# A change to a kernel

A Trainium2 kernel in Tile for eight cores. Each change is traced through the code before it is run; then its result is given, and at the end why.

## The inputs

From the reference program:

~~~python
D_MODEL = 1024
BATCH = 1
SEQ = 256
DEPTH = 2
CHUNK = 64
Q_BLOCK = 128
SSD_HEADS = 16
SSD_HEAD_DIM = 64
SSD_INNER = SSD_HEADS * SSD_HEAD_DIM
SSD_GROUPS = 2
SSD_STATE = 128
SSD_CONV = 4
SSD_CONV_DIM = SSD_INNER + 2 * SSD_GROUPS * SSD_STATE
SB_HEADS = 8
SB_HEAD_DIM = 64
SB_WIDTH = SB_HEADS * SB_HEAD_DIM
MLA_HEADS = 8
MLA_Q_RANK = 256
MLA_KV_RANK = 128
MLA_NOPE = 64
MLA_ROPE = 32
MLA_V = 64
ROPE_THETA = 10000.0
FOX_HEADS = 8
FOX_HEAD_DIM = 64
FOX_WIDTH = FOX_HEADS * FOX_HEAD_DIM
EVEN_IN = SSD_INNER + SSD_CONV_DIM + SSD_HEADS + 3 * SB_WIDTH
EVEN_OUT = SSD_INNER + SB_WIDTH
ODD_IN = MLA_Q_RANK + MLA_KV_RANK + MLA_ROPE + 3 * FOX_WIDTH + FOX_HEADS
ODD_OUT = MLA_HEADS * MLA_V + FOX_WIDTH
MOE_GROUPS = 4
MOE_EXPERTS_PER_GROUP = 4
MOE_EXPERTS = MOE_GROUPS * MOE_EXPERTS_PER_GROUP
MOE_TOP_K = 2
MOE_FF = 256
DEEPNORM_ALPHA = (2.0 * DEPTH) ** 0.25
DEEPNORM_BETA = (8.0 * DEPTH) ** -0.25
LN_EPS = 1e-5
RMS_EPS = 1e-6
N_EVEN = (DEPTH + 1) // 2
~~~

The reference program's inputs, by name, type and shape, before any split over the cores:

~~~text
x: bfloat16 [1, 256, 1024]
ev_w_in: bfloat16 [1, 1024, 4112]
ev_conv_w: bfloat16 [1, 4, 1536]
ev_conv_b: bfloat16 [1, 1536]
ev_dt_bias: bfloat16 [1, 16]
ev_a_log: bfloat16 [1, 16]
ev_d_skip: bfloat16 [1, 16]
ev_norm_g: bfloat16 [1, 1024]
ev_w_out: bfloat16 [1, 1536, 1024]
od_w_in: bfloat16 [1, 1024, 1960]
od_q_norm_g: bfloat16 [1, 256]
od_w_q_up: bfloat16 [1, 256, 768]
od_kv_norm_g: bfloat16 [1, 128]
od_w_kv_up: bfloat16 [1, 128, 1024]
od_f_bias: bfloat16 [1, 8]
od_w_out: bfloat16 [1, 1024, 1024]
ln1_g: bfloat16 [2, 1024]
ln1_b: bfloat16 [2, 1024]
ln2_g: bfloat16 [2, 1024]
ln2_b: bfloat16 [2, 1024]
moe_w_group: bfloat16 [2, 1024, 4]
moe_b_group: bfloat16 [2, 4]
moe_w_expert: bfloat16 [2, 1024, 16]
moe_b_expert: bfloat16 [2, 16]
moe_w_gate: bfloat16 [2, 16, 1024, 256]
moe_w_up: bfloat16 [2, 16, 1024, 256]
moe_w_down: bfloat16 [2, 16, 256, 1024]
~~~

## The kernel

This version passes the check below.

~~~python
import math
import ml_dtypes
import numpy as np
from concourse import mybir, bass
AF = mybir.ActivationFunctionType
ALU = mybir.AluOpType
AX = mybir.AxisListType
BF = mybir.dt.bfloat16
F32 = mybir.dt.float32
RG = [list(range(8))]
NEG = -1.0e30
ALPHA = 4.0 ** 0.25
DBG = None
def input_shard_spec():
    c = ("core_a", "core_b", "hbm")
    return {
        "moe_w_gate": (None, c, None, None),
        "moe_w_up": (None, c, None, None),
        "moe_w_down": (None, c, None, None),
        "od_w_q_up": (None, None, c),
        "od_w_kv_up": (None, None, c),
    }
def _consts():
    sel = np.zeros((8, 61, 16), np.float32)
    for r in range(8):
        for ct, j in enumerate((r, 8 + r // 4, 10 + r // 4)):
            for k in range(4):
                sel[r, k * 12 + j, ct * 5 + k] = 1.0
            sel[r, 48 + j, ct * 5 + 4] = 1.0
        sel[r, 60, 15] = 1.0
    selg = np.zeros((8, 16, 2, 128), np.float32)
    for r in range(8):
        selg[r, 2 * r, 0] = selg[r, 2 * r + 1, 1] = 1.0
    inv = 10000.0 ** (-(np.arange(0, 32, 2, dtype=np.float32) / 32.0))
    ang = np.arange(256, dtype=np.float32)[None, :] * inv[:, None].astype(np.float32)
    cos, sin = np.cos(ang), np.sin(ang)
    rope = np.concatenate([cos, cos, -sin, sin], 0)
    return sel.astype(ml_dtypes.bfloat16), selg.astype(ml_dtypes.bfloat16), rope.astype(np.float32)
def kernel(tc, ins, outs):
    nc = tc.nc
    V, S, G, T = nc.vector, nc.scalar, nc.gpsimd, nc.tensor
    out = outs[0]
    sel_np, selg_np, rope_np = _consts()
    MSC = 1.0 / math.sqrt(96.0)
    d_sel, d_selg = nc.inline_tensor(sel_np, name="cst_s"), nc.inline_tensor(selg_np, name="cst_g")
    d_rope = nc.inline_tensor(rope_np, name="cst_r")
    ET = mybir.EngineType
    NOSYNC = mybir.DependencyInfo(mybir.DependencyClass.NoSync, mybir.DependencyReason.DATA)
    SYNC = mybir.DependencyInfo(mybir.DependencyClass.Sync, mybir.DependencyReason.DATA)
    def dep(a, b, info=NOSYNC):
        tc.add_manual_dep(a.ins, b.ins.name, info, reason="order")
    phase = {"pre": None, "acts": []}
    def act_set(name):
        p = S.preload_act_table_set(name)
        for a in phase["acts"]:
            dep(p, a)
        phase["pre"], phase["acts"] = p, []
    def A(o, i, func, **kw):
        r = S.activation(o, i, func, **kw)
        if phase["pre"] is not None:
            dep(r, phase["pre"])
        phase["acts"].append(r)
        return r
    opened = {}
    def mm(o, l, r, start, stop):
        q0, n = o.base_partition(), o.shape[0]
        quads = range(q0 // 32, (q0 + n + 31) // 32)
        have = opened.setdefault(o.name, {})
        first = [q for q in quads if q not in have]
        assert not first or len(first) == len(quads)
        i = T.matmul(o, lhsT=l, rhs=r, start=bool(first), stop=stop, skip_group_check=True)
        for q in quads:
            if first:
                have[q] = i
            else:
                dep(i, have[q])
        return i
    with tc.sbuf_pool(name="sb", bufs=1) as pool, tc.sbuf_pool(name="rot", bufs=2) as rot, tc.psum_pool(name="ps", bufs=7) as psp, tc.psum_pool(name="pw", bufs=1) as pwp, tc.manual_schedule(engines={ET.PE, ET.SP}):
        cnt = [0]
        def sb(shape, dt=BF, name=None):
            cnt[0] += 1
            return pool.tile(shape, dt, name=f"{name or 't'}_{cnt[0]}")
        def tmp(shape, dt, tag):
            cnt[0] += 1
            return rot.tile(shape, dt, name=f"{tag}_{cnt[0]}", tag=tag)
        def ps(shape=(128, 512), dt=F32):
            cnt[0] += 1
            return psp.tile(list(shape), dt, name=f"p_{cnt[0]}", tag="bank")
        wt = sb([128, 512], BF, "wt")
        V.memset(wt[:], 0.0)
        pwt = pwp.tile([128, 512], F32, name="pwt")
        def warm(n):
            for _ in range(n):
                T.matmul(pwt[:], lhsT=wt[:, 0:128], rhs=wt[:], start=True, stop=True, skip_group_check=True)
        warm(6)
        act_set("natural_log_exp_and_others")
        x = ins["x"][0]
        zer = sb([128, 128], BF, "zer")
        G.memset(zer[:], 0.0)
        one_b = sb([128, 128], BF, "one_b")
        G.memset(one_b[:], 1.0)
        def mask(o, src, cmp, fill, sgn):
            G.affine_select(out=o, in_=src, pattern=[[sgn, 128]], compare_op=cmp, fill=fill, base=0, channel_multiplier=-sgn)
        cb = sb([128, 768], BF, "cb")
        ident, neg_strict, neg_causal, neg_causal_r = (cb[:, 128 * i_:128 * i_ + 128] for i_ in range(4))
        TRI = cb[:, 512:768]
        mask(ident, zer[:], ALU.not_equal, 1.0, 1)
        mask(neg_strict, zer[:], ALU.is_gt, NEG, 1)
        mask(TRI[:, 0:128], one_b[:], ALU.is_ge, 0.0, 1)
        G.memset(TRI[:, 128:256], 1.0)
        msk3 = sb([128, 384], BF, "msk3")
        G.tensor_copy(msk3[:, 0:256], TRI)
        G.tensor_copy(msk3[:, 256:384], TRI[:, 0:128])
        NTRI = sb([128, 256], BF, "NTRI")
        G.memset(NTRI[:, 128:256], -1.0)
        mask(NTRI[:, 0:128], NTRI[:, 128:256], ALU.is_ge, 0.0, -1)
        mask(neg_causal_r, zer[:], ALU.is_ge, NEG, -1)
        sel2 = sb([128, 64], F32, "sel2")
        for q_ in range(2):
            for c_ in range(2):
                b_ = 64 + 32 * q_
                G.tensor_copy(sel2[b_:b_ + 32, 32 * c_:32 * c_ + 32], ident[b_:b_ + 32, b_:b_ + 32])
        neg_chunk_r = sb([128, 128], BF, "ncr")
        G.memset(neg_chunk_r[:], 0.0)
        G.memset(neg_chunk_r[0:64, 64:128], NEG)
        xt = sb([128, 2, 1024], BF, "xt")
        nc.sync.dma_start(out=xt[:, 0], in_=x[0:128])
        nc.sync.dma_start(out=xt[:, 1], in_=x[128:256])
        pid = nc.sync.partition_id()
        W = ins["ev_w_in"][0].rearrange("(k p) f -> p k f", p=128)
        wtm = sb([128, 8, 66], BF, "wtm")
        wcv = pool.tile([128, 3, 8, 128], BF, name="wcv", tag="win")
        wqk = sb([128, 8, 128], BF, "wqk")
        wz = sb([128, 8, 128], BF, "wz")
        nc.sync.dma_start(out=wqk[:, :, 0:64], in_=W[:, :, bass.ds(pid * 64 + 2576, 64)])
        nc.sync.dma_start(out=wqk[:, :, 64:128], in_=W[:, :, bass.ds(pid * 64 + 3088, 64)])
        nc.sync.dma_start(out=wtm[:, :, 64:66], in_=W[:, :, bass.ds(pid * 2 + 2560, 2)])
        nc.sync.dma_start(out=wtm[:, :, 0:64], in_=W[:, :, bass.ds(pid * 64 + 3600, 64)])
        rowv = sb([1, 48], BF, "rowv")
        v1 = sb([61, 128], BF, "v1")
        selt = sb([61, 16], BF, "selt")
        nc.sync.dma_start(out=rowv[:, 0:2], in_=ins["ev_dt_bias"][0:1, bass.ds(pid * 2, 2)])
        nc.sync.dma_start(out=rowv[:, 2:4], in_=ins["ev_a_log"][0:1, bass.ds(pid * 2, 2)])
        nc.sync.dma_start(out=wcv[:, 0], in_=W[:, :, bass.ds(pid * 128 + 1024, 128)])
        nc.sync.dma_start(out=v1[0:48, :], in_=ins["ev_conv_w"][0].rearrange("k (j p) -> (k j) p", p=128))
        nc.sync.dma_start(out=v1[48:60, :], in_=ins["ev_conv_b"][0].rearrange("(j p) -> j p", p=128))
        grp = pid // 4
        nc.sync.dma_start(out=wcv[:, 1], in_=W[:, :, bass.ds(grp * 128 + 2048, 128)])
        nc.sync.dma_start(out=v1[60:61, :], in_=ins["ev_norm_g"][0:1, bass.ds(pid * 128, 128)])
        nc.sync.dma_start(out=selt[:], in_=d_sel[bass.ds(pid, 1)].rearrange("o k m -> (o k) m"))
        nc.sync.dma_start(out=rowv[:, 4:6], in_=ins["ev_d_skip"][0:1, bass.ds(pid * 2, 2)])
        nc.sync.dma_start(out=wcv[:, 2], in_=W[:, :, bass.ds(grp * 128 + 2304, 128)])
        nc.sync.dma_start(out=wz[:], in_=W[:, :, bass.ds(pid * 128, 128)])
        wo0y = pool.tile([128, 8, 1024], BF, name="wo0y", tag="wo")
        wo0s = sb([64, 8, 1024], BF, "wo0s")
        wr = sb([128, 2, 8, 20], BF, "wr")
        br = sb([1, 2, 20], BF, "br")
        mg, mu, md = [], [], []
        for l in range(2):
            mg.append(pool.tile([128, 2, 8, 256], BF, name=f"mg{l}", tag=f"mg{l}"))
            mu.append(pool.tile([128, 2, 8, 256], BF, name=f"mu{l}", tag=f"mu{l}"))
            md.append(pool.tile([128, 2, 2, 1024], BF, name=f"md{l}", tag=f"md{l}"))
        def load_wo0():
            wo = ins["ev_w_out"][0]
            nc.sync.dma_start(out=wo0s[:], in_=wo[1024:1536].rearrange("(k p) f -> p k f", p=64))
            load_wo0y(0)
        def load_wo0y(q):
            r0, r1 = ((0, 2), (2, 4), (4, 7), (7, 8))[q]
            return nc.sync.dma_start(out=wo0y[:, r0:r1], in_=ins["ev_w_out"][0][128 * r0:128 * r1].rearrange("(k p) f -> p k f", p=128))
        def load_router(l):
            r = [nc.sync.dma_start(out=wr[:, l, :, 0:4], in_=ins["moe_w_group"][l].rearrange("(k p) e -> p k e", p=128))]
            nc.sync.dma_start(out=wr[:, l, :, 4:20], in_=ins["moe_w_expert"][l].rearrange("(k p) e -> p k e", p=128))
            nc.sync.dma_start(out=br[:, l, 0:4], in_=ins["moe_b_group"][l:l + 1, :])
            nc.sync.dma_start(out=br[:, l, 4:20], in_=ins["moe_b_expert"][l:l + 1, :])
            return r
        def load_gu(l, es=(0, 1), part=0):
            r = []
            for e in es:
                if part in (0, 1):
                    r.append(nc.sync.dma_start(out=mg[l][:, e], in_=ins["moe_w_gate"][l, e].rearrange("(k p) f -> p k f", p=128)))
                if part in (0, 2):
                    r.append(nc.sync.dma_start(out=mu[l][:, e], in_=ins["moe_w_up"][l, e].rearrange("(k p) f -> p k f", p=128)))
            return r
        def load_md(l, es=(0, 1)):
            r = []
            for e in es:
                r.append(nc.sync.dma_start(out=md[l][:, e], in_=ins["moe_w_down"][l, e].rearrange("(k p) f -> p k f", p=128)))
            return r
        v2 = sb([67, 128], BF, "v2")
        selg = sb([16, 2, 128], BF, "selg")
        def late_loads(part):
            r = []
            for n, nm in enumerate(("ln1_g", "ln1_b", "ln2_g", "ln2_b")):
                if (n < 3) == (part == 1):
                    continue
                r.append(nc.sync.dma_start(out=v2[16 * n:16 * n + 16, :], in_=ins[nm][:, :].rearrange("l (k p) -> (l k) p", p=128)))
            if part == 0:
                return r
            r.append(nc.sync.dma_start(out=v2[64:66, :], in_=ins["od_q_norm_g"][0].rearrange("(k p) -> k p", p=128)))
            r.append(nc.sync.dma_start(out=v2[66:67, :], in_=ins["od_kv_norm_g"][0].rearrange("(k p) -> k p", p=128)))
            r.append(nc.sync.dma_start(out=selg[:], in_=d_selg[bass.ds(pid, 1)].rearrange("o e j m -> (o e) j m")))
            return r
        load_wo0()
        o1024 = sb([128, 128], BF, "o1024")
        G.memset(o1024[:], 1.0 / 1024)
        o256 = sb([128, 128], BF, "o256")
        G.memset(o256[:], 1.0 / 256)
        o128 = sb([128, 128], BF, "o128")
        G.memset(o128[:], 1.0 / 128)
        eps = sb([128, 2], F32, "eps")
        G.memset(eps[:, 0:1], 1e-5)
        G.memset(eps[:, 1:2], 1e-6)
        def dbg(name, ap):
            if DBG == name:
                t = sb(list(ap.shape), BF, "dbg")
                V.tensor_copy(t[:], ap)
                n = 1
                for s_ in ap.shape[1:]:
                    n *= s_
                o = out.tensor if False else out[0]
                nc.sync.dma_start(out=o.flatten()[0:ap.shape[0] * n].rearrange("(p f) -> p f", f=n), in_=t[:])
                return True
        xT = sb([128, 8, 256], BF, "xT")
        for a in range(2):
            for h in range(2):
                p = ps([128, 4, 128], BF)
                for k in range(4):
                    T.transpose(p[:, k, :], xt[:, a, (4 * h + k) * 128:(4 * h + k + 1) * 128], ident)
                if h == 0:
                    V.tensor_copy(xT[:, 0:4, a * 128:a * 128 + 128], p[:])
                else:
                    A(xT[:, 4:8, a * 128:a * 128 + 128], p[:], AF.Copy)
        if dbg("xT", xT[:].rearrange("p k t -> p (k t)")):
            return
        xo = sb([128, 8, 32], F32, "xo")
        G.tensor_copy(xo[:], xT[:, :, bass.ds(nc.gpsimd.partition_id() * 32, 32)])
        def bt(ap):
            return ap.unsqueeze(1).to_broadcast([128, 8, 32])
        def bt4(ap):
            return ap.unsqueeze(1).to_broadcast([128, 4, 32])
        def kk(tiles, k):
            return tiles[k // 4][:, k % 4, :]
        def bk(ap, n):
            return ap.unsqueeze(2).to_broadcast([128, n, 32])
        def v3(p, lo=0):
            return p[:, lo:lo + 256].rearrange("p (k t) -> p k t", t=32)
        pqk = ps()
        for k in range(8):
            mm(pqk[:, 0:256], wqk[:, k], xT[:, k], k == 0, k == 7)
        q0 = sb([64, 256], BF, "q0")
        V.tensor_scalar(q0[:], pqk[0:64, 0:256], 0.125, None, op0=ALU.mult)
        k0 = sb([64, 256], BF, "k0")
        A(k0[:], pqk[64:128, 0:256], AF.Copy)
        pvv = ps()
        for a in range(2):
            for k in range(8):
                mm(pvv[:, 66 * a:66 * a + 66], xT[:, k, a * 128:a * 128 + 128], wtm[:, k, :], k == 0, k == 7)
        pvv3 = pvv[:, 0:132].rearrange("p (a d) -> p a d", a=2)
        pv = ps()
        mm(pv[:, 16:20], one_b[0:1, :], rowv[:, 0:4], True, True)
        hvf = sb([128, 4], F32, "hvf")
        V.tensor_copy(hvf[:], pv[:, 16:20])
        def softplus_cols(xb, shape, name):
            m = sb(shape, F32, name + "m")
            V.tensor_scalar(m[:], xb, 40.0, None, op0=ALU.min)
            A(m[:], m[:], AF.Exp)
            l = sb(shape, F32, name + "l")
            A(l[:], m[:], AF.Ln, bias=1.0)
            o = sb(shape, F32, name + "o")
            V.tensor_tensor(o[:], l[:], xb, op=ALU.max)
            return o
        pcv = [ps() for _ in range(3)]
        pad = sb([128, 4, 259], BF, "pad")
        G.memset(pad[:, :, 0:3], 0.0)
        def proj(ct):
            for k in range(8):
                mm(pcv[ct][:, 0:256], wcv[:, ct, k], xT[:, k], k == 0, k == 7)
        def zlogits(p, last):
            mm(p[:, 0:256], k0[:, 0:128], q0[:], True, False)
            mm(p[:, 0:128], ident, neg_strict, False, last)
            mm(p[:, 256:384], k0[:, 128:256], q0[:, 128:256], True, False)
            mm(p[:, 256:384], ident, neg_strict, False, last)
        pz1 = ps()
        zlogits(pz1, True)
        proj(0)
        dtb = sb([128, 2, 2], F32, "dtb")
        V.tensor_tensor(dtb[:], pvv3[:, :, 64:66], hvf[:, 0:2].unsqueeze(1).to_broadcast([128, 2, 2]), op=ALU.add)
        ea = sb([128, 2], F32, "ea")
        A(ea[:], hvf[:, 2:4], AF.Exp)
        dt = softplus_cols(dtb[:], [128, 2, 2], "dt")
        da = sb([128, 2, 2], F32, "da")
        V.scalar_tensor_tensor(da[:], dt[:], -1.0, ea[:].unsqueeze(1).to_broadcast([128, 2, 2]), op0=ALU.mult, op1=ALU.mult)
        dah = sb([128, 2, 2, 2], BF, "dah")
        V.tensor_copy(dah[:, 0], da[:])
        V.tensor_tensor(dah[:, 1], da[:], dah[:, 0], op=ALU.subtract)
        zc = pool.tile([128, 384], F32, name="zc", tag="zc")
        V.tensor_scalar(zc[:], pz1[:, 0:384], 40.0, None, op0=ALU.min)
        A(zc[:], zc[:], AF.Exp)
        lz = pool.tile([128, 384], F32, name="lz", tag="lz")
        A(lz[:], zc[:], AF.Ln, bias=1.0)
        v0 = sb([128, 2, 64], BF, "v0")
        V.tensor_copy(v0[:], pvv3[:, :, 0:64])
        spz = sb([128, 384], F32, "spz")
        V.tensor_tensor(spz[:], lz[:], pz1[:, 0:384], op=ALU.max)
        sph_ = sb([128, 2, 384], BF, "sphl")
        A(sph_[:, 0], spz[:], AF.Copy)
        sphlo = V.tensor_tensor(sph_[:, 1], spz[:], sph_[:, 0], op=ALU.subtract)
        pac = ps()
        for hl in range(2):
            mm(pac[:, 0:2], TRI[:, 0:128], dah[:, hl, 0, :], hl == 0, hl == 1)
        for hl in range(2):
            mm(pac[:, 2:4], TRI[:, 128:256], dah[:, hl, 0, :], False, False)
            mm(pac[:, 2:4], TRI[:, 0:128], dah[:, hl, 1, :], False, hl == 1)
        nac = sb([128, 2, 2], F32, "nac")
        V.tensor_scalar(nac[:].rearrange("p a h -> p (a h)"), pac[:, 0:4], -1.0, None, op0=ALU.mult)
        L = sb([128, 2, 384], BF, "L")
        pl = ps()
        for h in range(2):
            for hl in range(2):
                dab = [dah[:, hl, a, h:h + 1].to_broadcast([128, 128]) for a in range(2)]
                mm(pl[:, 256 * h:256 * h + 256], dab[0], TRI, h + hl == 0, False)
                mm(pl[:, 256 * h + 128:256 * h + 256], dab[1], TRI[:, 0:128], False, hl == 1)
        mm(pv[:, 0:16], v1[:], selt[:], False, True)
        mm(pv[0:64, 20:21], one_b[0:1, 0:64], rowv[:, 4:5], False, True)
        mm(pv[64:128, 20:21], one_b[0:1, 0:64], rowv[:, 5:6], False, True)
        cvc = sb([128, 21], F32, "cvc")
        V.tensor_copy(cvc[:, 0:16], pv[:, 0:16])
        V.tensor_copy(cvc[:, 20:21], pv[:, 20:21])
        diag = sb([128, 12, 128], BF, "diag")
        for k in range(4):
            G.tensor_scalar(diag[:, 4 + k, :], ident, cvc[:, 5 + k:6 + k], None, op0=ALU.mult)
            A(diag[:, 8 + k, :], ident, AF.Copy, scale=cvc[:, 10 + k:11 + k])
        proj(1)
        pz2 = ps()
        zlogits(pz2, False)
        for hl in range(2):
            mm(pz2[:, 0:256], NTRI[:, 0:128], sph_[:, hl, 0:256], False, False)
            mm(pz2[:, 128:256], NTRI[:, 128:256], sph_[:, hl, 256:384], False, hl == 1)
            mm(pz2[:, 256:384], NTRI[:, 0:128], sph_[:, hl, 256:384], False, hl == 1)
        chain = [sphlo]
        def then(i):
            dep(i, chain[-1])
            chain.append(i)
        Ls = []
        for h in range(2):
            seg = pool.tile([128, 384], F32, name=f"seg{h}", tag=("zc", "lz")[h])
            then(V.tensor_scalar(seg[:, 0:256], pl[:, 256 * h:256 * h + 256], nac[:, 0, h:h + 1], 0.0, op0=ALU.add, op1=ALU.min))
            then(V.tensor_scalar(seg[:, 256:384], pl[:, 256 * h + 128:256 * h + 256], nac[:, 1, h:h + 1], 0.0, op0=ALU.add, op1=ALU.min))
            Ls.append(A(L[:, h], seg[:], AF.Exp))
        then(V.tensor_copy(pad[:, 1, 3:259], pcv[1][:, 0:256]))
        xcv = sb([128, 256], F32, "xcv")
        then(V.tensor_scalar(xcv[:], pcv[0][:, 0:256], cvc[:, 3:4], None, op0=ALU.mult))
        wsb = sb([128, 384], BF, "wsb")
        wsi = A(wsb[:], pz2[:, 0:384], AF.Exp)
        dep(wsi, Ls[1])
        proj(2)
        psb = ps()
        psi = mm(psb[0:64, 0:256], v0[:, 0, :], wsb[:, 0:256], True, False)
        mm(psb[0:64, 128:256], v0[:, 1, :], wsb[:, 256:384], False, True)
        sbo = sb([64, 256], BF, "sbo")
        for k in range(3):
            if k == 1:
                then(V.tensor_copy(pad[:, 2, 3:259], pcv[2][:, 0:256]))
                then(V.tensor_copy(sbo[:], psb[0:64, 0:256]))
            then(V.scalar_tensor_tensor(xcv[:, 3 - k:256], pcv[0][:, 0:253 + k], cvc[:, k:k + 1], xcv[:, 3 - k:256], op0=ALU.mult, op1=ALU.add))
        cvi = {}
        for ct in (1, 2):
            for k in range(4):
                cvi[ct] = mm(pcv[ct][:, 256:512], diag[:, ct * 4 + k, :], pad[:, ct, k:k + 256], k == 0, k == 3)
        dep(load_wo0y(1), cvi[1], SYNC)
        late_loads(0)
        if dbg("sbo", sbo[:]):
            return
        def bcast(o, i, pat, kind, **kw):
            with tc.collective(replica_groups=RG, shared_outs=[o], sems=1) as cc:
                inc = cc.remote_dma_broadcast_einops(o, i, remote_sem=cc.sems[0], **{kind: pat}, **kw)
                cc.wait_inc(cc.sems[0], 16, acquire=[o])
        def bcasts(oi, pat, kind):
            with tc.collective(replica_groups=RG, shared_outs=[o for o, _ in oi], sems=len(oi)) as cc:
                for j, (o, i) in enumerate(oi):
                    cc.remote_dma_broadcast_einops(o, i, remote_sem=cc.sems[j], **{kind: pat})
                for j, (o, i) in enumerate(oi):
                    cc.wait_inc(cc.sems[j], 16, acquire=[o])
        sr = sb([64, 8, 32], BF, "sr")
        bcast(sr[:], sbo[:], "R p (S t) -> S p R t", "rearrange")
        act_set("silu_and_others")
        BT = sb([128, 256], BF, "BT")
        o2 = A(BT[:], pcv[1][:, 256:512], AF.Silu, bias=cvc[:, 9:10])
        CT = sb([128, 256], BF, "CT")
        o3 = A(CT[:], pcv[2][:, 256:512], AF.Silu, bias=cvc[:, 14:15])
        dep(o3, o2)
        xsT = sb([128, 256], BF, "xsT")
        o1 = A(xsT[:], xcv[:], AF.Silu, bias=cvc[:, 4:5])
        dep(o1, o3)
        pcb = ps()
        dep(load_wo0y(2), mm(pcb[:, 0:256], BT[:, 0:128], CT[:], True, True), SYNC)
        late_loads(1)
        mm(pcb[:, 256:384], BT[:, 128:256], CT[:, 128:256], True, True)
        xsd = sb([128, 2, 128], BF, "xsd")
        pt = ps([128, 2, 128], BF)
        for a in range(2):
            T.transpose(pt[:, a, :], xsT[:, a * 128:a * 128 + 128], ident)
        cbm = sb([128, 384], BF, "cbm")
        V.tensor_tensor(cbm[:], pcb[:, 0:384], msk3[:], op=ALU.mult)
        for a in range(2):
            for h in range(2):
                xdi = A(xsd[:, a, 64 * h:64 * h + 64], pt[:, a, 64 * h:64 * h + 64], AF.Copy, scale=dt[:, a, h:h + 1])
        xsf = sb([128, 256], F32, "xsf")
        dep(A(xsf[:], xcv[:], AF.Silu, bias=cvc[:, 4:5]), xdi)
        pz = ps()
        for k in range(8):
            mm(pz[:, 0:256], wz[:, k], xT[:, k], k == 0, k == 7)
        sz = sb([128, 256], F32, "sz")
        A(sz[:], pz[:, 0:256], AF.Silu)
        def pos_half(h):
            for d in range(4 * h, 4 * h + 4):
                for r in range(8):
                    mm(pos[:, 32 * d:32 * d + 32], wo0s[:, r, d * 128:d * 128 + 128], sr[:, r, :], r == 0, r == 7)
        pos = ps()
        M = sb([128, 2, 384], BF, "M")
        py = ps()
        V.tensor_tensor(M[:], L[:], cbm[:].unsqueeze(1).to_broadcast([128, 2, 384]), op=ALU.mult)
        for h in range(2):
            mm(py[64 * h:64 * h + 64, 0:256], xsd[:, 0, 64 * h:64 * h + 64], M[:, h, 0:256], True, False)
            mm(py[64 * h:64 * h + 64, 128:256], xsd[:, 1, 64 * h:64 * h + 64], M[:, h, 256:384], False, True)
        pos_half(0)
        pos_half(1)
        y2 = sb([128, 256], F32, "y2")
        V.scalar_tensor_tensor(y2[:], xsf[:], cvc[:, 20:21], py[:, 0:256], op0=ALU.mult, op1=ALU.add)
        yz = sb([128, 256], F32, "yz")
        yzi = V.tensor_tensor(yz[:], y2[:], sz[:], op=ALU.mult)
        if dbg("yz", yz[:]):
            return
        y3 = sb([128, 3, 256], BF, "y3")
        A(y3[:, 2], yz[:], AF.Square)
        y3i = V.tensor_scalar(y3[:, 0], yz[:], cvc[:, 15:16], None, op0=ALU.mult)
        V.scalar_tensor_tensor(y3[:, 1], yz[:], cvc[:, 15:16], y3[:, 0], op0=ALU.mult, op1=ALU.subtract)
        act_set("natural_log_exp_and_others")
        yr = sb([128, 3, 8, 32], BF, "yr")
        bcast(yr[:], y3[:], "R p c (S t) -> S p c R t", "rearrange")
        dep(load_wo0y(3), y3i, SYNC)
        def layer_norm(pre, gcol, bcol, name, last=False, after=None, nw=5, pxf=False):
            p, pm_ = ps(), ps()
            for h in range(2):
                st = tmp([128, 4, 2, 32], BF, f"sq{h}")
                sqi = A(st[:, :, 1, :], pre[h][:], AF.Square)
                if after is not None:
                    dep(sqi, after)
                V.tensor_copy(st[:, :, 0, :], pre[h][:])
                for k in range(4):
                    mm(p[:, 0:64], o1024[:], st[:, k].rearrange("p c t -> p (c t)"), h + k == 0, h + k == 4)
                for k in range(4):
                    mm(pm_[:, 0:32], o1024[:], st[:, k, 0, :], h + k == 0, h + k == 4)
            warm(3 if last else nw)
            m2 = tmp([128, 32], F32, "m2")
            A(m2[:], p[:, 0:32], AF.Square)
            var = tmp([128, 32], F32, "var")
            vi = V.tensor_tensor(var[:], p[:, 32:64], m2[:], op=ALU.subtract)
            A(var[:], var[:], AF.Ln, bias=eps[:, 0:1])
            rs = tmp([128, 32], F32, "rs")
            A(rs[:], var[:], AF.Exp, scale=-0.5)
            u, u3, xb, xf = ([tmp([128, 4, 32], dt_, f"{nm}{h}") for h in range(2)] for nm, dt_ in (("u", F32), ("u3", F32), ("xb", BF), ("xf", F32)))
            gv = [bk(vec[:, gcol + 4 * h:gcol + 4 * h + 4], 4) for h in range(2)]
            bv = [bk(vec[:, bcol + 4 * h:bcol + 4 * h + 4], 4) for h in range(2)]
            ui = V.tensor_tensor(u[1][:], pre[1][:], bt4(pm_[:, 0:32]), op=ALU.subtract)
            dep(vi, ui)
            dep(V.tensor_tensor(u[0][:], pre[0][:], bt4(pm_[:, 0:32]), op=ALU.subtract), vi)
            G.tensor_tensor(u[1][:], u[1][:], gv[1], op=ALU.mult)
            V.tensor_tensor(u[0][:], u[0][:], gv[0], op=ALU.mult)
            prev = None
            for o_, i_, w_, op_ in [(u3[h], u[h], bt4(rs[:]), ALU.mult) for h in range(2)] + [(xb[h], u3[h], bv[h], ALU.add) for h in range(2)]:
                cur = V.tensor_tensor(o_[:], i_[:], w_, op=op_)
                if prev is not None:
                    dep(cur, prev)
                prev = cur
            if last:
                return None, xb
            for h in range(2):
                (G if pxf and h else V).tensor_tensor(xf[h][:], u3[h][:], bv[h], op=ALU.add)
            return xf, xb
        def lo_part(xf, xb):
            lo = [tmp([128, 4, 32], BF, f"lo{h}") for h in range(2)]
            for h in (1, 0):
                V.tensor_tensor(lo[h][:], xf[h][:], xb[h][:], op=ALU.subtract)
            return lo
        warm(5)
        t2 = sb([128, 8, 32], F32, "t2")
        V.scalar_tensor_tensor(t2[:], xo[:], ALPHA, v3(pos), op0=ALU.mult, op1=ALU.add)
        poh = [ps(), ps()]
        def outp(h, rs_, ds_=range(4)):
            first = None
            for d in ds_:
                for r in rs_:
                    i_ = mm(poh[h][:, 64 * d:64 * d + 64], wo0y[:, r, (4 * h + d) * 128:(4 * h + d) * 128 + 128], yr[:, 0:2, r, :], r == 0, r == 7)
                    first = first or i_
            return first
        arr = outp(0, range(7))
        for i_ in load_gu(0, (0,)) + load_router(0) + load_gu(0, (1,), 1):
            dep(i_, arr, SYNC)
        pss = ps()
        for r in range(8):
            mm(pss[:, 0:32], o1024[:], yr[:, 2, r, :], r == 0, r == 7)
        rr = sb([128, 32], F32, "rr")
        A(rr[:], pss[:, 0:32], AF.Ln, bias=eps[:, 1:2])
        rrs = sb([128, 32], F32, "rrs")
        A(rrs[:], rr[:], AF.Exp, scale=-0.5)
        outp(1, range(7), (0, 1))
        outp(0, (7,))
        outp(1, range(7), (2, 3))
        outp(1, (7,))
        pv2 = ps()
        mm(pv2[:, 0:67], v2[:], ident[0:67, 0:67], True, True)
        vec = sb([128, 67], F32, "vec")
        A(vec[:], pv2[:, 0:67], AF.Copy)
        warm(1)
        pre, t0, t1 = ([tmp([128, 4, 32], F32, f"{nm}{h}") for h in range(2)] for nm in ("pre", "t0", "t1"))
        po3 = [poh[h][:, 0:256].rearrange("p (d c t) -> p d c t", d=4, c=2) for h in range(2)]
        for h in range(2):
            t0i = A(t0[h][:], po3[h][:, :, 1, :], AF.Copy)
            V.tensor_tensor(t1[h][:], po3[h][:, :, 0, :], t0[h][:], op=ALU.add)
            V.tensor_tensor(t1[h][:], t1[h][:], bt4(rrs[:]), op=ALU.mult)
            V.tensor_tensor(pre[h][:], t1[h][:], t2[:, 4 * h:4 * h + 4], op=ALU.add)
        xf, xb = layer_norm(pre, 0, 16, "l1", after=t0i, nw=7)
        Wd = ins["od_w_in"][0].rearrange("(k p) f -> p k f", p=128)
        wsh = pool.tile([128, 8, 416], BF, name="wsh", tag="win")
        wfq = sb([128, 8, 128], BF, "wfq")
        wfv = sb([128, 8, 65], BF, "wfv")
        wqu = sb([128, 2, 128], BF, "wqu")
        wkv = sb([128, 128], BF, "wkv")
        fb = sb([1, 1], BF, "fb")
        rope = sb([128, 256], F32, "rope")
        ropo = sb([128, 32], F32, "ropo")
        G.memset(rope[0:64, :], 1.0)
        def load_od():
            r = [nc.sync.dma_start(out=wsh[:], in_=Wd[:, :, 0:416])]
            r.append(nc.sync.dma_start(out=wfq[:, :, 0:64], in_=Wd[:, :, bass.ds(pid * 64 + 416, 64)]))
            nc.sync.dma_start(out=wfq[:, :, 64:128], in_=Wd[:, :, bass.ds(pid * 64 + 928, 64)])
            nc.sync.dma_start(out=wfv[:, :, 0:64], in_=Wd[:, :, bass.ds(pid * 64 + 1440, 64)])
            nc.sync.dma_start(out=wfv[:, :, 64:65], in_=Wd[:, :, bass.ds(pid * 1 + 1952, 1)])
            nc.sync.dma_start(out=wqu[:, :, 0:96], in_=ins["od_w_q_up"][0].rearrange("(k p) f -> p k f", p=128))
            nc.sync.dma_start(out=wkv[:], in_=ins["od_w_kv_up"][0])
            nc.sync.dma_start(out=fb[:], in_=ins["od_f_bias"][0:1, bass.ds(pid, 1)])
            nc.sync.dma_start(out=rope[64:128, :], in_=d_rope[:, :])
            nc.sync.dma_start(out=ropo[64:128, :], in_=d_rope[:, bass.ds(pid * 32, 32)])
            return r
        wo1b = []
        def load_wo1(h):
            if not wo1b:
                wo1b.append(pool.tile([128, 8, 1024], BF, name="wo1", tag="wo"))
            wo = ins["od_w_out"][0]
            a, c = h // 2, h % 2
            return [nc.sync.dma_start(out=wo1b[0][64 * a:64 * a + 64, 4 * c:4 * c + 4], in_=wo[512 * a + 256 * c:512 * a + 256 * c + 256].rearrange("(k p) f -> p k f", p=64))]
        def moe(l, xf, xb):
            xr = [pool.tile([128, 8, 2, 32], BF, name=f"xr{l}{h}", tag=f"xr{h}") for h in range(4)]
            bcasts([(xr[h][:], xb[h // 2][:, 2 * (h % 2):2 * (h % 2) + 2, :]) for h in range(4)], "R p k t -> S p R k t", "repeat")
            lo = lo_part(xf, xb)
            pl = ps()
            mm(pl[0:32, 0:20], one_b[0:1, 0:32], br[:, l, :], True, False)
            for k in range(8):
                mm(pl[0:32, 0:20], kk(xb, k), wr[:, l, k, :], False, False)
            warm(2 - l)
            for k in range(8):
                rlast = mm(pl[0:32, 0:20], kk(lo, k), wr[:, l, k, :], False, k == 7)
            for i_ in load_gu(l, (1,), 2) + load_md(l, (0,)):
                dep(i_, rlast, SYNC)
            lg = pl
            sc = tmp([32, 16], F32, "sc")
            V.tensor_reduce(sc[:, 0:1], lg[0:32, 0:4], axis=AX.X, op=ALU.max)
            V.tensor_scalar(sc[:, 1:2], sc[:, 0:1], -1.0, None, op0=ALU.mult)
            ge = tmp([32, 4], F32, "ge")
            A(ge[:], lg[0:32, 0:4], AF.Exp, bias=sc[:, 1:2], accum_out=sc[:, 2:3])
            pen = tmp([32, 4], F32, "pen")
            V.tensor_scalar(pen[:], lg[0:32, 0:4], sc[:, 0:1], NEG, op0=ALU.is_lt, op1=ALU.mult)
            el = tmp([32, 4, 4], F32, "el")
            V.tensor_tensor(el[:], lg[0:32, 4:20].rearrange("p (g e) -> p g e", e=4), pen[:].unsqueeze(2).to_broadcast([32, 4, 4]), op=ALU.add)
            elf = el[:].rearrange("p g e -> p (g e)")
            V.max(sc[:, 8:16], elf)
            V.tensor_scalar(sc[:, 3:4], sc[:, 8:9], -1.0, None, op0=ALU.mult)
            ee = tmp([32, 16], F32, "ee")
            A(ee[:], elf, AF.Exp, bias=sc[:, 3:4])
            ew = tmp([32, 16], F32, "ew")
            V.scalar_tensor_tensor(ew[:], elf, sc[:, 9:10], ee[:], op0=ALU.is_ge, op1=ALU.mult, accum_out=sc[:, 4:5])
            V.tensor_tensor(sc[:, 5:6], sc[:, 4:5], sc[:, 2:3], op=ALU.mult)
            V.reciprocal(sc[:, 6:7], sc[:, 5:6])
            gt = tmp([32, 16], BF, "gt")
            V.tensor_scalar(gt[:], ew[:], sc[:, 6:7], None, op0=ALU.mult)
            act_set("silu_and_others")
            hid = tmp([128, 4, 256], BF, "hid")
            gb = tmp([128, 2, 256], BF, "gb")
            held = []
            for e in range(2):
                for f in range(2):
                    p = ps()
                    for h in range(4):
                        if e == 0 and f == 1 and h == 3:
                            pgt = ps([16, 32], BF)
                            pgi = T.transpose(pgt[:], gt[:], ident[0:32, 0:32])
                            for i_ in load_md(l, (1,)) + (load_od() if l == 0 else []):
                                dep(i_, pgi, SYNC)
                            gT = tmp([16, 32], BF, "gT")
                            V.tensor_copy(gT[:], pgt[:])
                            gr = tmp([16, 8, 32], BF, "gr")
                            bcast(gr[:], gT[:], "R e t -> S e R t", "repeat")
                        elif e == 1 and f == 0 and h == 2:
                            pgb = ps()
                            for j in range(2):
                                mm(pgb[:, 256 * j:256 * j + 256], selg[:, j, :], gr[:].rearrange("e r t -> e (r t)"), True, True)
                            A(gb[:].rearrange("p j t -> p (j t)"), pgb[:], AF.Copy)
                        for w_, o_ in ((mg, p[:, 0:256]), (mu, p[:, 256:512])):
                            for k in range(2):
                                mm(o_, w_[l][:, e, 2 * h + k, f * 128:f * 128 + 128], xr[h][:, :, k, :], h + k == 0, h + k == 4)
                    sg = pool.tile([128, 256], BF, name=f"sg{l}{e}{f}", tag=f"sg{e}{f}")
                    A(sg[:], p[:, 0:256], AF.Silu)
                    held.append((e, f, p, sg))
                    if e == 0:
                        continue
                    for ee_, ff, p_, sg_ in held:
                        s2 = tmp([128, 256], BF, "s2")
                        V.tensor_tensor(s2[:], p_[:, 256:512], gb[:, ee_, :], op=ALU.mult)
                        V.tensor_tensor(hid[:, 2 * ee_ + ff, :], sg_[:], s2[:], op=ALU.mult)
                    held = []
            yss, yys = [], []
            for hq in range(2):
                nb = 2 * hq + 2
                pp = [ps() for _ in range(nb)]
                def dst_(i):
                    return pp[i // 2][:, 256 * (i % 2):256 * (i % 2) + 256] if hq == 0 else pp[i][:, 0:256]
                for kf in ((0, 1, 2), (3,)) if hq == 0 else (range(4),):
                    for i in range(4):
                        d = hq * 4 + i
                        for f in kf:
                            mm(dst_(i), md[l][:, f // 2, f % 2, d * 128:d * 128 + 128], hid[:, f, :], f == 0, f == 3)
                for q in range(2):
                    qq = 2 * hq + q
                    w = (2, 2, 3, 1)[qq]
                    ys = pool.tile([128, 8, w, 32], BF, name=f"ys{l}{qq}", tag=f"ys{qq}")
                    yy = pool.tile([128, 8, w, 32], BF, name=f"yy{l}{qq}", tag=f"yy{qq}")
                    if hq == 0:
                        dst = ys[:].rearrange("p s d t -> p d s t")
                        src = pp[q][:].rearrange("p (d s t) -> p d s t", d=2, t=32)
                        if q == 0:
                            V.tensor_copy(dst, src)
                        else:
                            A(dst, src, AF.Copy)
                    else:
                        for d2 in range(w):
                            src = pp[3 * q + d2][:, 0:256].rearrange("p (s t) -> p s t", t=32)
                            if (q + d2) % 2 == 0:
                                V.tensor_copy(ys[:, :, d2, :], src)
                            else:
                                A(ys[:, :, d2, :], src, AF.Copy)
                    yss.append(ys)
                    yys.append(yy)
            bcasts([(yys[q][:], yss[q][:]) for q in range(4)], "R p S d t -> S p R d t", "rearrange")
            act_set("natural_log_exp_and_others")
            pre = []
            for h in range(2):
                pm = ps()
                warm(h)
                for q in range(2):
                    c0, c1 = ((0, 64), (64, 128), (0, 96), (96, 128))[2 * h + q]
                    for r in range(8):
                        yin = mm(pm[:, c0:c1], ident, yys[2 * h + q][:, r].rearrange("p d t -> p (d t)"), r == 0, r == 7)
                        if l + h + q + r == 0:
                            for i_ in load_wo1(0) + load_wo1(1):
                                dep(i_, yin, SYNC)
                pre.append(tmp([128, 4, 32], F32, f"pre{h}"))
                V.scalar_tensor_tensor(pre[h][:], xf[h][:], ALPHA, pm[:, 0:128].rearrange("p (k t) -> p k t", t=32), op0=ALU.mult, op1=ALU.add)
            warm(1)
            return layer_norm(pre, 32 + 8 * l, 48 + 8 * l, f"l2{l}", last=l == 1, pxf=l == 0)
        xf, xb = moe(0, xf, xb)
        wkp = sb([128, 8, 128], BF, "wkp")
        for q_ in range(2):
            G.tensor_copy(wkp[:, :, 64 * q_:64 * q_ + 32], wsh[:, :, 384:416])
            G.tensor_copy(wkp[:, :, 64 * q_ + 32:64 * q_ + 48], wsh[:, :, 400:416])
            G.tensor_copy(wkp[:, :, 64 * q_ + 48:64 * q_ + 64], wsh[:, :, 384:400])
        G.tensor_copy(wqu[:, :, 96:112], wqu[:, :, 80:96])
        G.tensor_copy(wqu[:, :, 112:128], wqu[:, :, 64:80])
        xrs = [sb([128, 4, 8, 32], BF, f"xq{h}") for h in range(2)]
        bcasts([(xrs[h][:], xb[h][:]) for h in range(2)], "R p k t -> S p k R t", "repeat")
        def xrk(k):
            return xrs[k // 4][:, k % 4]
        xlo = lo_part(xf, xb)
        pc = ps()
        pkp = ps()
        for xp in (xb, xlo):
            for c in range(3):
                for k in range(8):
                    mm(pc[:, 32 * c:32 * c + 32], wsh[:, k, c * 128:c * 128 + 128], kk(xp, k), False, xp is xlo and k == 7)
        for xp in (xb, xlo):
            for k in range(8):
                mm(pkp[:, 0:32], wkp[:, k, :], kk(xp, k), False, xp is xlo and k == 7)
        sqc = sb([128, 96], BF, "sqc")
        A(sqc[:], pc[:, 0:96], AF.Square)
        ka = sb([128, 32], F32, "ka")
        V.tensor_tensor(ka[64:128], pkp[64:128, 0:32], ropo[64:128], op=ALU.mult)
        pcg = sb([128, 3, 32], F32, "pcg")
        for c in range(3):
            V.tensor_scalar(pcg[:, c, :], pc[:, 32 * c:32 * c + 32], vec[:, 64 + c:65 + c], None, op0=ALU.mult)
        pst = ps()
        for c in range(2):
            mm(pst[:, 32 * c:32 * c + 32], o256[:], sqc[:, 0:32], c == 0, False)
            mm(pst[:, 32 * c:32 * c + 32], o256[:], sqc[:, 32:64], False, True)
        mm(pst[:, 64:96], o128[:], sqc[:, 64:96], True, True)
        pfm = ps()
        def fm_half(a, ks=range(8)):
            for k in ks:
                mm(pfm[:, 65 * a:65 * a + 65], xrk(k)[:, 4 * a:4 * a + 4, :].rearrange("p r t -> p (r t)"), wfv[:, k, :], k == 0, k == 7)
            if ks[-1] == 7:
                mm(pfm[:, 65 * a + 64:65 * a + 65], one_b[0:1, :], fb[:], False, True)
        mm(pkp[64:128, 128:160], sel2[64:128, :], ka[64:128, :], False, True)
        fm_half(0)
        rl = sb([128, 96], F32, "rl")
        A(rl[:], pst[:, 0:96], AF.Ln, bias=eps[:, 1:2])
        rq = sb([128, 96], F32, "rq")
        A(rq[:], rl[:], AF.Exp, scale=-0.5)
        fm_half(1)
        pfq = ps()
        for k in range(8):
            gate4 = mm(pfq[:, 0:256], wfq[:, k], xrk(k).rearrange("p r t -> p (r t)"), k == 0, k == 7)
            if k == 2:
                for i_ in load_wo1(2) + load_wo1(3) + load_gu(1, (0,)):
                    dep(i_, gate4, SYNC)
        cn = sb([128, 3, 32], F32, "cn")
        cs = [sb([128, 4, 32], BF, "cs") for _ in range(2)]
        for h in range(2):
            G.memset(cs[h][0:64, 3, :], 0.0)
        cki = V.tensor_copy(cs[0][64:128, 3, :], pkp[64:128, 128:160])
        csi = V.tensor_tensor(cs[0][:, 0:3], pcg[:], rq[:].rearrange("p (c t) -> p c t", t=32), op=ALU.mult)
        dep(csi, cki)
        cni = V.tensor_tensor(cn[:], pcg[:], rq[:].rearrange("p (c t) -> p c t", t=32), op=ALU.mult)
        dep(cni, csi)
        V.tensor_tensor(cs[1][64:128, 3, :], pkp[64:128, 128:160], cs[0][64:128, 3, :], op=ALU.subtract)
        V.tensor_tensor(cs[1][:, 0:3], cn[:], cs[0][:, 0:3], op=ALU.subtract)
        cr = [sb([128, 4, 8, 32], BF, "cr") for _ in range(2)]
        bcasts([(cr[h][:], cs[h][:]) for h in range(2)], "R p c t -> S p c R t", "repeat")
        def crv(h, c):
            return cr[h][:, c].rearrange("p r t -> p (r t)")
        fx = sb([128, 2, 1], F32, "fx")
        fm3 = pfm[:, 0:130].rearrange("p (a d) -> p a d", d=65)
        V.tensor_scalar(fx[:], fm3[:, :, 64:65], -1.0, None, op0=ALU.mult)
        sp = softplus_cols(fx[:], [128, 2, 1], "fsp")
        sph = sb([128, 2, 2, 1], BF, "sph")
        V.tensor_copy(sph[:, 0], sp[:])
        V.tensor_tensor(sph[:, 1], sp[:], sph[:, 0], op=ALU.subtract)
        fk = sb([64, 256], BF, "fk")
        A(fk[:], pfq[64:128, 0:256], AF.Copy)
        fq = sb([64, 256], BF, "fq")
        V.tensor_scalar(fq[:], pfq[0:64, 0:256], 0.125, None, op0=ALU.mult)
        fv = sb([128, 2, 64], BF, "fv")
        V.tensor_copy(fv[:], fm3[:, :, 0:64])
        pat = ps()
        eni = {}
        def attention(q, k, v, negr, half, fcum=None):
            pr = ps()
            if fcum is not None:
                for hl in range(2):
                    spb = [fcum[:, hl, a, 0:1].to_broadcast([128, 128]) for a in range(2)]
                    mm(pr[:, 0:128], spb[0], TRI[:, 0:128], False, False)
                    mm(pr[:, 128:384], spb[0], TRI, False, False)
                    mm(pr[:, 256:384], spb[1], TRI[:, 0:128], False, False)
                yield
            mm(pr[:, 0:128], q[:, 0:128], k[:, 0:128], True, False)
            mm(pr[:, 128:384], q[:, 128:256], k[:], True, False)
            mm(pr[:, 0:128], ident, negr, False, True)
            mm(pr[:, 256:384], ident, negr, False, True)
            mx = tmp([128, 2], F32, "mx")
            V.tensor_reduce(mx[:, 1:2], pr[:, 128:384], axis=AX.X, op=ALU.max, negate=True)
            V.tensor_reduce(mx[:, 0:1], pr[:, 0:128], axis=AX.X, op=ALU.max, negate=True)
            yield
            e = tmp([128, 384], BF, "e")
            sm = tmp([128, 2], F32, "sm")
            ei = A(e[:, 128:384], pr[:, 128:384], AF.Exp, bias=mx[:, 1:2], accum_out=sm[:, 1:2])
            A(e[:, 0:128], pr[:, 0:128], AF.Exp, bias=mx[:, 0:1], accum_out=sm[:, 0:1])
            if fcum is not None:
                dep(ei, mki)
            rc = tmp([128, 2], F32, "rc")
            V.reciprocal(rc[:], sm[:])
            en = tmp([128, 384], BF, "en")
            eni[half] = V.tensor_scalar(en[:, 128:384], e[:, 128:384], rc[:, 1:2], None, op0=ALU.mult)
            if fcum is None:
                A(en[:, 0:128], e[:, 0:128], AF.Copy, scale=rc[:, 0:1])
            else:
                V.tensor_scalar(en[:, 0:128], e[:, 0:128], rc[:, 0:1], None, op0=ALU.mult)
            yield
            pt_ = ps([128, 384], BF)
            for b_ in range(3):
                T.transpose(pt_[:, 128 * b_:128 * b_ + 128], en[:, 128 * b_:128 * b_ + 128], ident)
            et = tmp([128, 384], BF, "et")
            eti = V.tensor_copy(et[:], pt_[:])
            if half == 1:
                dep(eti, eni[0])
            yield
            o = pat[64 * half:64 * half + 64]
            mm(o[:, 0:256], v[:, 0, :], et[:, 0:256], True, False)
            mm(o[:, 128:256], v[:, 1, :], et[:, 256:384], False, True)
            yield
        fox = attention(fq, fk, fv, neg_causal_r, 1, sph)
        pk, pq, pv_ = ps(), ps(), ps()
        for h in range(2):
            mm(pk[0:64, 0:256], wkv[:, 0:64], crv(h, 2), h == 0, h == 1)
            for c in range(2):
                mm(pq[:, 0:256], wqu[:, c, :], crv(h, c), False, c + h == 2)
            if h == 0:
                next(fox)
                for a in range(2):
                    mm(pv_[:, 64 * a:64 * a + 64], crv(0, 2)[:, 128 * a:128 * a + 128], wkv[:, 64:128], True, True)
        mq = sb([128, 256], F32, "mq")
        mk = sb([128, 256], F32, "mk")
        mki = A(mk[0:64], pk[0:64, 0:256], AF.Copy)
        G.tensor_tensor(mk[64:128], crv(0, 3)[64:128], crv(1, 3)[64:128], op=ALU.add)
        mqi = V.scalar_tensor_tensor(mq[:], pq[:, 0:256], MSC, rope[:], op0=ALU.mult, op1=ALU.mult)
        mv = sb([128, 2, 64], BF, "mv")
        next(fox)
        mla = attention(mq, mk, mv, neg_chunk_r, 0)
        next(mla)
        A(mv[:].rearrange("p a d -> p (a d)"), pv_[:, 0:128], AF.Copy)
        next(fox)
        warm(5)
        next(mla)
        next(fox)
        warm(1)
        next(mla)
        next(fox)
        next(mla)
        warm(4)
        ao = sb([128, 256], BF, "ao")
        V.tensor_copy(ao[:], pat[:, 0:256])
        if dbg("ao", ao[:]):
            return
        aor = sb([128, 8, 32], BF, "aor")
        bcast(aor[:], ao[:], "R p (S t) -> S p R t", "rearrange")
        wo1 = wo1b[0]
        pre = []
        for h in range(2):
            po = ps()
            for d in range(4):
                for r in range(8):
                    arr = mm(po[:, 32 * d:32 * d + 32], wo1[:, r, (4 * h + d) * 128:(4 * h + d) * 128 + 128], aor[:, r, :], r == 0, r == 7)
                    if h + d + r == 0:
                        for i_ in load_router(1) + load_gu(1, (1,), 1):
                            dep(i_, arr, SYNC)
            pre.append(tmp([128, 4, 32], F32, f"pre{h}"))
            V.scalar_tensor_tensor(pre[h][:], xf[h][:], ALPHA, po[:, 0:128].rearrange("p (k t) -> p k t", t=32), op0=ALU.mult, op1=ALU.add)
        xf, xb = layer_norm(pre, 8, 24, "l3", nw=7)
        xf, xb = moe(1, xf, xb)
        ots = []
        for h in range(2):
            po = ps([32, 4, 128], BF)
            for k in range(4):
                T.transpose(po[:, k, :], xb[h][:, k, :], ident)
            ots.append(sb([32, 512], BF, "ot"))
            if h == 0:
                V.tensor_copy(ots[0][:], po[:].rearrange("p k d -> p (k d)"))
            else:
                A(ots[1][:], po[:].rearrange("p k d -> p (k d)"), AF.Copy)
        orr = [pool.tile([32, 8, 256], BF, name=f"orr{q}", tag=("wo", "mg0", "mu0", "md0")[q]) for q in range(4)]
        bcasts([(orr[q][:], ots[q // 2][:, 256 * (q % 2):256 * (q % 2) + 256]) for q in range(4)], "R p f -> S p R f", "repeat")
        for q in range(4):
            nc.sync.dma_start(out=out[0][:, 256 * q:256 * q + 256].rearrange("(r t) f -> t r f", t=32), in_=orr[q][:])
~~~

## The check

Each version is built for the chip and then run in the instruction-level simulator with its race detector on. The run must end, and the outputs must be finite and agree with the reference within bounds. A version can fail by a data race, a semaphore race, a deadlock, NaN or inf, wrong values, a read of memory that it has not written, or a refusal by the build. The simulator fills memory that was never written with NaN and refuses most reads of bytes that still belong to an earlier tile. Tile gives a tile its slot at its first write; tiles of one tag take their slots in the order in which the code first writes them, while other ready work may be reordered; a deadlock over slots is found when the kernel is built. The race detector takes semaphore waits and drains, with what follows from them, as order. Queue order serves between TensorE's matmuls and transposes, except in the row-tile case below; on another engine it does not order a compute instruction's write after an earlier compute instruction's read, whatever the distance. It also counts as data races, when nothing orders them, two engines on one PSUM bank and 32-partition quadrant, reads included; two matmuls from different row tiles of one tiling mode into one bank and quadrant; and two Pool instructions in which different Q7 cores both read or both write the same 16 partitions, the cores being counted from each operand's start partition. A wait on an engine's compute instruction covers its earlier compute instructions. Most reads of SBUF or PSUM bytes last written under another tensor's name are refused, padding included.

## Change 1, to the kernel above

~~~diff
--- before.py
+++ after.py
@@ -2,6 +2,8 @@
 import ml_dtypes
 import numpy as np
 from concourse import mybir, bass
+from concourse.libnrt import PhysicalAddress
+from concourse.replica_groups import get_dma_mask_from_physical, logical_to_physical_core_id
 AF = mybir.ActivationFunctionType
 ALU = mybir.AluOpType
 AX = mybir.AxisListType
@@ -517,9 +519,11 @@
         po3 = [poh[h][:, 0:256].rearrange("p (d c t) -> p d c t", d=4, c=2) for h in range(2)]
         for h in range(2):
             t0i = A(t0[h][:], po3[h][:, :, 1, :], AF.Copy)
-            V.tensor_tensor(t1[h][:], po3[h][:, :, 0, :], t0[h][:], op=ALU.add)
+            t1i = V.tensor_tensor(t1[h][:], po3[h][:, :, 0, :], t0[h][:], op=ALU.add)
+            if h == 1:
+                dep(prei, t1i)
             V.tensor_tensor(t1[h][:], t1[h][:], bt4(rrs[:]), op=ALU.mult)
-            V.tensor_tensor(pre[h][:], t1[h][:], t2[:, 4 * h:4 * h + 4], op=ALU.add)
+            prei = V.tensor_tensor(pre[h][:], t1[h][:], t2[:, 4 * h:4 * h + 4], op=ALU.add)
         xf, xb = layer_norm(pre, 0, 16, "l1", after=t0i, nw=7)
         Wd = ins["od_w_in"][0].rearrange("(k p) f -> p k f", p=128)
         wsh = pool.tile([128, 8, 416], BF, name="wsh", tag="win")
@@ -854,7 +858,19 @@
                 V.tensor_copy(ots[0][:], po[:].rearrange("p k d -> p (k d)"))
             else:
                 A(ots[1][:], po[:].rearrange("p k d -> p (k d)"), AF.Copy)
-        orr = [pool.tile([32, 8, 256], BF, name=f"orr{q}", tag=("wo", "mg0", "mu0", "md0")[q]) for q in range(4)]
-        bcasts([(orr[q][:], ots[q // 2][:, 256 * (q % 2):256 * (q % 2) + 256]) for q in range(4)], "R p f -> S p R f", "repeat")
-        for q in range(4):
-            nc.sync.dma_start(out=out[0][:, 256 * q:256 * q + 256].rearrange("(r t) f -> t r f", t=32), in_=orr[q][:])
+        orr = [pool.tile([32, 8, 512], BF, name=f"orr{h}", tag=("mg0", "mu0")[h]) for h in range(2)]
+        with tc.collective(replica_groups=RG, shared_outs=[orr[h][:] for h in range(2)], sems=2) as cc:
+            for arm in tc.SwitchCoreId([ET.Pool], n=256):
+                r = arm.logical % 8
+                root = logical_to_physical_core_id(arm.logical - r, arm.node_id_4, trn_type="TRN2")
+                to = PhysicalAddress.from_phys(root, node_id=arm.node_id_4)
+                free = get_dma_mask_from_physical(arm.pa.phys, root)
+                legal = [e for e in range(16) if free >> e & 1][:8]
+                mask = sum(1 << e for e in legal)
+                for h in range(2):
+                    cc.remote_dma(orr[h][:, r, :], ots[h][:], remote_sem=cc.sems[h], pid=to.pnc, routing_id=to.rid, dma_engine_mask=mask)
+                if r == 0:
+                    for h in range(2):
+                        cc.wait_inc(cc.sems[h], 8 * len(legal), acquire=[orr[h][:]])
+        for h in range(2):
+            nc.sync.dma_start(out=out[0][:, 512 * h:512 * h + 512].rearrange("(r t) f -> t r f", t=32), in_=orr[h][:])
~~~

### Trace

1. The diff, hunk by hunk.
 - Imports: `PhysicalAddress`, `get_dma_mask_from_physical`, `logical_to_physical_core_id`.
 - Layer-0 residual loop: names `t1i` and `prei`, and adds `dep(prei, t1i)` at h = 1. It touches `t1`, `pre` and `poh` on VectorE.
 - Output tiles: four `[32, 8, 256]` tiles in tags `wo`, `mg0`, `mu0`, `md0` become two `[32, 8, 512]` tiles in `mg0`, `mu0`.
 - Output gather: `bcasts` to all cores becomes per-core `remote_dma` to one root. Two semaphores are used, and the wait stands only under `if r == 0`.
 - Store: four DMAs of 256 columns become two of 512 columns, outside the per-core switch.

2. Residual loop, by hand. At h = 0 `prei` names the add writing `pre[0]`. At h = 1 the new `t1i` reads `po3[1]` and `t0[1]`, then `dep(prei, t1i)` runs before `prei` is rebound. `dep(a, b)` makes a follow b, as in `dep(r, phase["pre"])`. So the `pre[0]` add follows the first add of h = 1. Could this make a cycle? That add needs `poh[1]` from TensorE and `t0[1]` from ScalarE, and neither needs `pre[0]`. The tags `t10`, `t11`, `pre0`, `pre1` are separate, so no slot is held across the edge. `prei` is bound before its use. The edge closes without a cycle.

3. PSUM in the same loop. ScalarE reads `poh[h]` into `t0[h]`, and VectorE then reads `poh[h]` with `t0[h]` as its second operand. Could both read one bank together? The wait for `t0[h]` puts the VectorE read after the ScalarE read of that bank. For h = 1 VectorE uses another bank than h = 0. The reordering leaves each data dependency in place, and the values of `pre` are unchanged.

4. Space and shapes of `orr`. One tile needs 8 * 512 * 2 = 8192 bytes per partition. `mg{l}` is `[128, 2, 8, 256]` BF, 2 * 8 * 256 * 2 = 8192 bytes, and `mu0` is equal. Tags keep their size. `orr[h][:, r, :]` is `[32, 512]`, matching `ots[h]` at `[32, 512]`. Tags `mg0` and `mu0` were last used by `mg[0]` and `mu[0]`, whose reads end in `moe(0, ...)`. Layer 1 uses `mg1` and `mu1`, so no live weights are overwritten.

5. Counting increments on the root. For each core the mask holds at most eight engines: `legal = [...][:8]`. If each chosen engine posts one increment, eight senders give 8 * 8 = 64 on `cc.sems[h]` when each sender has eight legal engines. The root waits for `8 * len(legal)`, also 64 then. Could a sender with fewer legal engines starve the wait? The mask function's body is left out, so no failure is shown here. Could the wait pass early? The Trainium skill's DMA page says that each participating engine's last descriptor is a strongly ordered write that lands after that engine's data, and that only the full count means all data landed. The wait takes the whole sum, and the two halves have separate semaphores, so no partial count is used.

6. Senders, by hand. Logical core 0: r = 0, root is itself, target slice `orr[h][:, 0, :]`. Core 3: r = 3, root is physical core of logical 0, slice `[:, 3, :]`. Core 7: slice `[:, 7, :]`. The slices are disjoint, so eight writers do not overlap. All write into the root's memory. `ots[h]` is produced by VectorE for h = 0 and ScalarE for h = 1 before the collective reads it. On the root both tiles become complete.

7. Who writes `orr` on cores 1 to 7? The removed `bcasts` used pattern `"R p f -> S p R f"` with `"repeat"`, which delivered every sender's data to every core, and `wait_inc(cc.sems[j], 16, acquire=[o])` ran on every core. The new `remote_dma` names only `pid=to.pnc, routing_id=to.rid`, the root. No local copy is made on a core with r > 0. `shared_outs=[orr[h][:] ...]` declares the buffers but supplies no bytes in the printed lines. So on core 3, all eight slices of `orr[0]` and `orr[1]` remain unwritten.

8. Who reads it there? The closing lines are

 `for h in range(2): nc.sync.dma_start(out=out[0][:, 512 * h:...], in_=orr[h][:])`

 They stand outside `for arm in tc.SwitchCoreId(...)` and outside `if r == 0`, so all eight cores execute them. On core 3 the h = 0 DMA reads 32 partitions by 8192 bytes of the `mg0` slot. Those bytes were last written by `load_gu(0, ...)` into `mg[0][:, e]`, under the name `mg0`. The h = 1 DMA reads the `mu0` slot, last written under `mu0`. Does any line close this? The acquire in `cc.wait_inc(...)` belongs to r = 0 only, and even an acquire would not bring data. The check refuses most reads of bytes last written under another tensor's name.

9. What if those bytes were let through? Core 3 would store layer-0 gate and up weights as `out`: finite but wrong on that core. That would matter only if such a core's output is compared; the printed lines do not tell which cores' outputs are. The refusal of the read comes before the comparison in any case.

10. Weighing. The residual edge, the tile sizes, the slot reuse and the root's semaphore total show no fault. The unconditional store from `orr` on seven cores that never receive data is certain on every schedule and is met at `nc.sync.dma_start(... in_=orr[0][:])`. The forecast is a refused read of another tile's bytes. The remaining doubt is whether non-root cores are held to that rule, or whether the collective's declaration of `shared_outs` marks the bytes as the new tile's.

Verdict before the run: it reads memory that it has not written, or goes out of bounds (chance of passing: 32 in 100).

### Result

The version read memory that it had not written, or went out of bounds.

~~~text
concourse.bass_interp.WorkerFailure: Worker process crashed during simulation: 4 (exit code 1), 5 (exit code 1)
Worker 4 raised RuntimeError: Attempt to read data for sbuf tensor orr0_1771 (id: 261) accessed memory that's potentially conflicting with
- mg0_179 (line 162, id: 26)
(The other workers' errors are in this exception's `raised`, and on stderr.)
~~~

## Trying a fix

Steps 7 and 8 found this fault. Worker 4 is a core with r = 3: no sender targets its `orr[0]`, yet the common store reads it. That is `orr0_1771` (id 261), whose slot still holds bytes of `mg0_179` (id 26). The crash list also names worker 5. This repair stores only where the gather lands.

~~~diff
--- before.py
+++ after.py
@@ -873,4 +873,4 @@
                     for h in range(2):
                         cc.wait_inc(cc.sems[h], 8 * len(legal), acquire=[orr[h][:]])
-        for h in range(2):
-            nc.sync.dma_start(out=out[0][:, 512 * h:512 * h + 512].rearrange("(r t) f -> t r f", t=32), in_=orr[h][:])
+                    for h in range(2):
+                        nc.gpsimd.dma_start(out=out[0][:, 512 * h:512 * h + 512].rearrange("(r t) f -> t r f", t=32), in_=orr[h][:])
~~~

Only the root now reads `orr`, and its acquire makes each store wait for that arm's count. The stores go on Pool, the engine the switch names. Three risks remain: a DMA inside the collective's arm may be refused by the build, cores with r > 0 no longer write `out`, which fails if their outputs are compared, and `8 * len(legal)` may not match every sender's mask. Chance of passing: 60 in 100.

The patched version passed the check.

The pass confirms that the store can stand in the root's arm on Pool, and that the count suffices in the simulator; the patched version was not run on a chip. The patch cures the fault: no core reads `orr` unless it received the data. It gives up the store on the seven other cores, whose `out` this code no longer writes. The pass suggests that their outputs are not compared. The residual-loop edge was not tested alone.

## Why change 1 failed

The deciding rule is the check's own: most reads of bytes last written under another tensor's name are refused, as this DMA's read was. Before the change the `bcasts` filled `orr` on every core, which protected the common store. The arm `if r == 0` only announces the count; the join pads the other arms up to it, so a store after the join does not hang on the other cores, and it gains no bytes either. The same read of `orr[1]` over `mu0` would likely have been next (not run).

On a chip those cores would store stale weights. That the patched version passes although they store nothing suggests that only the root's output counts, so the objection is likely the checker's alone; not run on a chip.

The trace in hindsight. The forecast of the trace was right. Steps 7 and 8 decided it. The counts hold: 8 * 512 * 2 = 8192 bytes for `orr`, equal to 2 * 8 * 256 * 2 for `mg0`; with eight legal engines, eight senders give 64. Step 5 rested on the mask function's left-out body, and said so. The result settles both doubts of step 10: non-root cores are held to the rule, and `shared_outs` does not mark bytes as written. Step 9 left open which cores' outputs are compared; the patched version stores nothing on the other cores and still passes, which suggests that theirs are not.

To carry over. When a broadcast to all cores becomes a send to one root, list every later read of the receive buffer that stands outside the root's arm, and ask who writes those bytes on the cores that receive nothing.
